# A change to a kernel

A Trainium2 kernel in raw Bass. Each change is traced through the code before it is run; then its result is given, and at the end why.

## The inputs

From the reference program:

~~~python
D_MODEL = 1024
BATCH = 1
SEQ = 512
DEPTH = 1
MLA_HEADS = 4
MLA_Q_RANK = 384
MLA_KV_RANK = 256
MLA_NOPE = 128
MLA_ROPE = 64
MLA_V = 128
ROPE_THETA = 10000.0
ATTN_BLOCK = 128
GLA_HEADS = 4
GLA_DK = 64
GLA_DV = 128
GLA_GATE_RANK = 16
GLA_GATE_NORM = 16.0
GLA_CHUNK = 64
MIX_WIDTH = MLA_HEADS * MLA_V + GLA_HEADS * GLA_DV
IN_SIZES = (MLA_Q_RANK, MLA_KV_RANK, MLA_ROPE,
            GLA_HEADS * GLA_DK, GLA_HEADS * GLA_DK, GLA_HEADS * GLA_DV,
            GLA_GATE_RANK, GLA_GATE_RANK, GLA_HEADS * GLA_DV)
IN_WIDTH = sum(IN_SIZES)
PEER_HEADS = 8
PEER_NKEYS = 128
PEER_EXPERTS = PEER_NKEYS * PEER_NKEYS
PEER_DKEY = 256
PEER_TOPK = 16
PEER_BLOCK = 128
NORM_EPS = 1e-6
kernel_name = 'hymba_mla_gla_peer_adaln_encoder'
_drawn_inputs = setup_inputs
def setup_inputs(seed: int = 0) -> dict:
    key = jax.random.key(seed)
    ks = jax.random.split(key, 32)
    L, D = DEPTH, D_MODEL
    nrm = lambda k, shape, fan: jax.random.normal(k, shape, jnp.float32) * (fan ** -0.5)
    gain = lambda k, shape: 1.0 + 0.05 * jax.random.normal(k, shape, jnp.float32)
    x = jax.random.normal(ks[0], (BATCH, SEQ, D), jnp.float32)
    c = jax.random.normal(ks[1], (BATCH, D), jnp.float32)
    offsets = jax.random.randint(ks[2], (BATCH, 1), 0, 1024, dtype=jnp.int32)
    positions = jnp.arange(SEQ, dtype=jnp.int32)[None, :] + offsets
    return {
        'x': x,
        'c': c,
        'positions': positions,
        'w_ada': 0.5 * nrm(ks[3], (L, D, 6 * D), D),
        'b_ada': 0.01 * jax.random.normal(ks[4], (L, 6 * D), jnp.float32),
        'g_pre_mix': gain(ks[5], (L, D)),
        'g_post_mix': gain(ks[6], (L, D)),
        'w_in': nrm(ks[7], (L, D, IN_WIDTH), D),
        'g_q_latent': gain(ks[8], (L, MLA_Q_RANK)),
        'w_q_up': nrm(ks[9], (L, MLA_Q_RANK, MLA_HEADS * (MLA_NOPE + MLA_ROPE)), MLA_Q_RANK),
        'g_kv_latent': gain(ks[10], (L, MLA_KV_RANK)),
        'w_kv_up': nrm(ks[11], (L, MLA_KV_RANK, MLA_HEADS * (MLA_NOPE + MLA_V)), MLA_KV_RANK),
        'w_gate_fwd': nrm(ks[12], (L, GLA_GATE_RANK, GLA_HEADS * GLA_DK), GLA_GATE_RANK),
        'b_gate_fwd': 0.1 * jax.random.normal(ks[13], (L, GLA_HEADS * GLA_DK), jnp.float32),
        'w_gate_bwd': nrm(ks[14], (L, GLA_GATE_RANK, GLA_HEADS * GLA_DK), GLA_GATE_RANK),
        'b_gate_bwd': 0.1 * jax.random.normal(ks[15], (L, GLA_HEADS * GLA_DK), jnp.float32),
        'g_gla_norm': gain(ks[16], (L, GLA_DV)),
        'w_out': nrm(ks[17], (L, MIX_WIDTH, D), MIX_WIDTH),
        'g_pre_ffn': gain(ks[18], (L, D)),
        'g_post_ffn': gain(ks[19], (L, D)),
        'w_peer_q': nrm(ks[20], (L, D, PEER_HEADS * PEER_DKEY), D),
        'sub_keys_1': nrm(ks[21], (L, PEER_NKEYS, PEER_DKEY // 2), PEER_DKEY // 2),
        'sub_keys_2': nrm(ks[22], (L, PEER_NKEYS, PEER_DKEY // 2), PEER_DKEY // 2),
        'expert_u': nrm(ks[23], (L, PEER_EXPERTS, D), D),
        'expert_v': nrm(ks[24], (L, PEER_EXPERTS, D), D),
    }
def setup_inputs(seed=0):
    import zlib
    import numpy as np
    out = dict(_drawn_inputs(seed))
    spreads = {}
    factors = {'g_q_latent': 4.312, 'g_post_ffn': 3.942}
    for name, (base, spread) in spreads.items():
        noise = np.random.default_rng([zlib.crc32(name.encode()), seed]).standard_normal(out[name].shape)
        drawn = base * np.exp(spread * noise) if base else spread * noise
        out[name] = __import__('jax').numpy.asarray(drawn.astype(out[name].dtype))
    for name, factor in factors.items():
        out[name] = (out[name] * factor).astype(out[name].dtype)
    return out
~~~

## The kernel

This version passes the check below. Parts that the changes do not touch are left out, as marked.

~~~python
import concourse.bass as bass
from concourse import mybir
from contextlib import ExitStack
P = 128
D, SEQ = 1024, 512
KD, NT = D // P, SEQ // P
Q_RANK, KV_RANK = 384, 256
MLA_H, NOPE, ROPE, DV = 4, 128, 64, 128
GLA_H, DK, CHUNK = 4, 64, 64
NCH = SEQ // CHUNK
GATE_RANK, GATE_NORM = 16, 16.0
PH, NKEYS, DKEY, TOPK = 8, 128, 256, 16
# ... lines 13 to 23 left out
N_MOD = 6 * KD
COL_B = 0
COL_GPM, COL_GQM, COL_GPF, COL_GQF = N_MOD, N_MOD + 8, N_MOD + 16, N_MOD + 24
COL_GQL = N_MOD + 32
COL_GKVL = COL_GQL + 3
COL_BG = COL_GKVL + 2
# ... lines 30 to 42 stand in the diff
O_CONST = O_COLS + NCOLS + (NCOLS & 1)
O_KEYS = O_CONST + NCONST
O_X = 1280
O_SMALL = O_X + NT * D
O_UP = 5600
O_W = O_UP + 5120
O_ADA = O_W + 8 * 1024
O_H1T = O_ADA + 8192
O_LAT = O_H1T + KD * SEQ
# ... lines 52 to 54 left out
O_R = O_KG + 2 * SEQ
O_VG = O_R + 4 * SEQ
O_GL = O_VG + 4 * SEQ
O_E = O_GL + SEQ
# ... lines 59 to 64 stand in the diff
O_FOUT = O_W
O_BC = O_H1T
O_SLOTS = [(O_ADA if b < 4 else O_LAT) + (b % 4) * 2 * D for b in range(NB)]
O_JUNK = O_LAT + 4 * 2 * D
O_H2 = O_GL
O_H2T = O_H2 + NT * D
# ... lines 71 to 77 stand in the diff
    ctx = ExitStack()
    with ctx:
        A = ctx.enter_context(nc.sbuf_tensor("arena", [P, SBUF_WORDS], f32))
        ps = ctx.enter_context(nc.psum_tensor("ps", [P, 8, 512], f32))
        def sem(name):
            return ctx.enter_context(nc.semaphore(name))
        def at(off, *shape):
            n = 1
            for s in shape:
                n *= s
            v = A[:, off:off + n]
            if len(shape) == 2:
                return v.rearrange("p (a b) -> p a b", a=shape[0])
            if len(shape) == 3:
                return v.rearrange("p (a b c) -> p a b c", a=shape[0], b=shape[1])
            return v
        cols = at(O_COLS, NCOLS)
        const = at(O_CONST, NCONST)
        ident, ones = const[:, K_ID:K_ID + P], const[:, K_ONES:K_ONES + P]
        tri = const[:, K_TRI:K_TRI + 2 * CHUNK].rearrange("p (d i) -> p d i", d=2)
        scan_keep = const[:, K_SCAN:K_SCAN + SEQ]
        iota = const[:, K_IOTA:K_IOTA + TOPK]
        keys = at(O_KEYS, 2, NKEYS)
        X = at(O_X, NT, D)
        small = at(O_SMALL, 224)
        mod = small[:, 0:N_MOD]
        ss, sd, rstd = small[:, 48:52], small[:, 52:56], small[:, 56:60]
# ... lines 105 to 107 left out
        smax = small[:, 160:176]
        eps = cols[:, COL_EPS:COL_EPS + 1]
        cact = at(O_E, D)
        craw = at(O_TAB, D)
# ... lines 112 to 124 stand in the diff
        tmp = at(O_TMP, 2, SEQ)
# ... lines 126 to 134 stand in the diff
        soft = at(O_W + 6144, 4, SEQ)
        qdec = at(O_H1T, 2, GLA_H, SEQ)
        kinv = at(O_ADA + 4096, 4, SEQ)
        kdecT = at(O_ADA + 6144, 4, SEQ)
        gtmp = at(O_END, 3, SEQ)
        kdec = at(O_ADA, 4, 2, 512)
        state = at(O_E, 4, 7 * 256)
        att = [at(O_QG, GLA_H, 512), at(O_LAT, GLA_H, 512)]
        gsq = at(O_TMP, 2, SEQ)
        grs = at(O_END, 2, SEQ)
        diag8 = at(O_E, 8, 512)
        bcast = at(O_BC, 4, D)
        wout = at(O_W, KD, D)
        h2, h2T = at(O_H2, NT, D), at(O_H2T, KD, SEQ)
        junk = at(O_JUNK, 1, D)
        yacc, ring = at(O_YACC, NT, D), [at(o, 2 * D) for o in O_SLOTS]
        wpq, qT = at(O_WQ, KD, DKEY), at(O_QT, 2, SEQ)
        fout = at(O_FOUT, NT, D)
# ... lines 153 to 168 left out
        etop = small_buf(NT * TOPK).rearrange("p (a b) -> p a b", a=NT)
        gates = small_buf(NT * TOPK).rearrange("p (a b) -> p a b", a=NT)
        adot = small_buf(NT * TOPK).rearrange("p (a b) -> p a b", a=NT)
        agelu = small_buf(NT * TOPK).rearrange("p (a b) -> p a b", a=NT)
# ... lines 173 to 188 stand in the diff
                                               sem("gate_exp"))
        vg_done, vg_evac = sem("vg_done"), sem("vg_evac")
        upq_done, up_act, up_dve = sem("upq_done"), sem("up_act"), sem("up_dve")
        s_done, max_ready, exp_done, prob_ready = (sem("s_done"), sem("max_ready"), sem("exp_done"),
# ... lines 193 to 217 left out
        def linker(eng, own):
            count = {}
            def tell(ins, s=own):
                count[s.name] = count.get(s.name, 0) + 1
                ins.then_inc(s, 1)
            def link(ins, s=own):
                tell(ins, s)
                eng.wait_ge(s, count[s.name])
            return tell, link
        def hold(eng, s, value):
# ... lines 228 to 262 stand in the diff
                load_win(n)
            sp.wait_ge(vg_done, NT)
            sp.wait_ge(kdec_ready, 8)
            sp.wait_ge(qdec_ready, 8)
            sp.dma_start(wout, wout_d).then_inc(wout_in, 16)
            sp.wait_ge(mix_ready, GLA_H)
            sp.dma_start(wpq, wpq_d[0]).then_inc(wpq_in, 16)
            with sp.Fori(1, PH) as h:
                sp.wait_ge(query_done, h * 2)
                sp.dma_start(wpq, wpq_d[bass.ds(h, 1)].rearrange("o p k n -> p (o k) n")).then_inc(wpq_in, 16)
            for t in range(NT):
                sp.wait_ge(out_ready, t + 1)
                sp.dma_start(out_d[t * P:(t + 1) * P, :], fout[:, t]).then_inc(out_written, 16)
            sp.wait_ge(out_written, 16 * NT)
        @block.gpsimd
        def _(pool):
            g = nc.gpsimd
            _, link = linker(pool, pool_step)
            for n in range(24):
                if n >= 4:
                    pool.wait_ge(ada_used, 2 * (n - 3))
                g.dma_start(ada[:, n % 4], ada_d[:, n, :, :]).then_inc(ada_in[n % 4], 16)
# ... lines 285 to 321 left out
            fetch(0)
            with pool.Fori(1, PH) as h:
                fetch(h)
        @block.scalar
# ... lines 326 to 363 stand in the diff
                act.wait_ge(z_read, i + 1)
                link(a.activation(soft[:, i], gate[:, i], ACT.Abs))
                link(a.activation(soft[:, i], soft[:, i], ACT.Exp, scale=-1.0))
                tell(a.activation(soft[:, i], soft[:, i], ACT.Ln, bias=1.0), gate_exp)
            for t in range(NT):
                act.wait_ge(vg_done, t + 1)
# ... lines 370 to 378 stand in the diff
                if i >= 1:
                    act.wait_ge(qdec_ready, 2 * i)
                    act.wait_ge(kdec_ready, 2 * i)
                tell(a.activation(gtmp[:, 0], gate[:, i], ACT.Exp, scale=1.0 / GATE_NORM), decay_dve)
                tell(a.activation(gtmp[:, 1], gate[:, i], ACT.Exp, scale=-1.0 / GATE_NORM), decay_ready)
                act.wait_ge(sums_ready, 2 * i + 2)
                tell(a.activation(gtmp[:, 2], tmp[:, i % 2], ACT.Exp, scale=1.0 / GATE_NORM), decay_ready)
                link(a.activation(edge[:, i], gate[:, i][:, (CHUNK - 1 if i < 2 else 0)::CHUNK], ACT.Exp,
                                  scale=1.0 / GATE_NORM), decay_dve)
            scale = (NOPE + ROPE) ** -0.5
            for n in range(16 + 2):
                if n < 16:
# ... lines 391 to 393 left out
                    tell(a.activation(prob[:, n % 4], ps[:, n % 4], ACT.Exp, scale=scale,
                                      bias=nmax[:, n:n + 1], accum_out=rsum[:, n:n + 1]), exp_done)
# ... lines 396 to 427 left out
            def square_y(t):
                act.wait_ge(y_done, t + 1)
                b0 = 2 * (t % 2)
                link(a.activation(junk[:, 0].rearrange("p (a b) -> p a b", a=2), ps[:, b0:b0 + 2], ACT.Square,
                                  accum_out=ss[:, t:t + 1]))
# ... lines 433 to 450 left out
            def copy_query(h, half):
# ... lines 452 to 454 left out
                a.activation(qT[:, half], ps[:, 4 + half], ACT.Copy).then_inc(query_evac, 1)
            def exp_top(h, t):
                act.wait_ge(topk_done, 4 * h + t + 1)
                a.activation(etop[:, t], tops[:, t], ACT.Exp, bias=nmx[:, t:t + 1],
                             accum_out=tsum[:, t:t + 1]).then_inc(topk_exp, 1)
            def pair(h, t, q):
# ... lines 461 to 467 left out
                for s in (2 * q, 2 * q + 1):
                    a.activation(wexp[:, t, s:s + 1], agelu[:, t, s:s + 1], ACT.Copy,
                                 scale=gates[:, t, s:s + 1]).then_inc(weight_done, 1)
                for s in (2 * q, 2 * q + 1):
# ... lines 472 to 475 left out
                    a.activation(dg[:, s % 4], ident, ACT.Copy,
                                 scale=wexp[:, t, s:s + 1]).then_inc(diag_ready, 1)
            def weigh(h, more):
                for t in range(NT):
                    for q in range(TOPK // 2):
                        first = isinstance(h, int) and h == 0 and t == 0
# ... lines 482 to 493 left out
            def last_tiles():
# ... lines 495 to 497 left out
                for half in range(2):
                    act.wait_ge(query_done, half + 1)
                    a.activation(qT[:, half, 2 * P:], ps[:, 4 + half, 2 * P:], ACT.Copy).then_inc(query_evac, 1)
            def square_sums(t):
                act.wait_ge(y_taken, NT * (PH - 1) + t + 1)
                link(a.activation(junk[:, 0], yacc[:, t], ACT.Square, accum_out=ss[:, t:t + 1]))
                link(a.activation(sd[:, t:t + 1], ss[:, t:t + 1], ACT.Sqrt, scale=1.0 / D, bias=eps),
# ... lines 505 to 517 left out
            with act.Fori(1, PH - 1) as h:
                weigh(h, True)
            weigh(PH - 1, False)
            square_sums(3)
# ... lines 522 to 559 stand in the diff
                pe.wait_ge(win_in[i % 8], 16 * (i // 8 + 1))
                w = wring[:, i % 8].rearrange("p (k m) -> p k m", k=2)
                for t in range(NT):
                    for kk in range(2):
                        k = 2 * j + kk
                        last = mm(ps[:, 4 + t], h1T[:, k, t * P:(t + 1) * P], w[:, kk], start=(k == 0),
                                  stop=(k == KD - 1), skip_group_check=True)
                    if j == 3:
                        last.then_inc(vg_done, 1)
            for u in range(16):
                if u == 0:
                    pe.wait_ge(lat_ready, 3)
# ... lines 572 to 581 stand in the diff
                    for k in range(2):
                        last = mm(ps[:, u % 4], wkvup[:, k, (u - 8) * P:(u - 7) * P], latT[:, 3 + k],
                                  start=(k == 0), stop=(k == 1))
                else:
                    for k in range(2):
                        last = mm(ps[:, u % 4], latT[:, 3 + k, (u - 12) * P:(u - 11) * P], wkvup[:, k, 512:1024],
                                  start=(k == 0), stop=(k == 1))
                last.then_inc(upq_done, 1)
            def scores(n):
# ... lines 591 to 596 left out
                mm(ps[:, n % 4], qn[:, h, q * P:(q + 1) * P], kn[:, h], start=True, stop=False)
                mm(ps[:, n % 4], qr[r:r + 64, h // 2, q * P:(q + 1) * P], krope[r:r + 64],
                   start=False, stop=True).then_inc(s_done, 1)
            def values(h):
                pe.wait_ge(pt_evac, 4 * h + 4)
                if h:
                    pe.wait_ge(o_evac, h)
# ... lines 604 to 610 stand in the diff
                scores(n)
            for n in range(16):
                pe.wait_ge(prob_ready, n + 1)
                if n >= 2:
                    pe.wait_ge(pt_evac, n - 1)
                for k in range(NT):
                    last = nc.tensor.transpose(ps[:, 4 + n % 2, k * P:(k + 1) * P],
                                               prob[:, n % 4, k * P:(k + 1) * P], ident)
                last.then_inc(pt_done, 1)
# ... lines 620 to 626 left out
            for i in range(4):
                for t in range(NT):
                    last = nc.tensor.transpose(ps[:, i, t * P:(t + 1) * P], kdecT[:, i, t * P:(t + 1) * P], ident)
                last.then_inc(kd_done, 1)
            for i in range(4):
# ... lines 632 to 641 left out
                for c in range(7):
                    cc = c if d == 0 else 7 - c
                    last = mm(ps[:, b0 + c // 2, (c % 2) * 256:(c % 2 + 1) * 256],
                              kdec[:, i, cc % 2, (cc // 2) * P:(cc // 2 + 1) * P],
                              vg[:, cc // 2, p * 256:(p + 1) * 256], start=True, stop=True)
                last.then_inc(ds_done, 1)
# ... lines 648 to 650 left out
            for d in range(2):
                for h in range(GLA_H):
                    i = d * 2 + h // 2
                    n = d * GLA_H + h
                    for t in range(NT):
                        for par in range(2):
                            k0 = t * P + par * 64
                            last = mm(ps[par * 64:par * 64 + 64, 4 + n // 2,
                                         (n % 2) * 256 + t * 64:(n % 2) * 256 + t * 64 + 64],
                                      kinv[:, i, k0:k0 + 64], qdec[:, d, h, k0:k0 + 64], start=True, stop=True)
                    last.then_inc(att_done, 1)
# ... lines 662 to 664 left out
            for h in range(GLA_H):
                p = h // 2
                for t in range(NT):
# ... lines 668 to 677 left out
                    for j, (o0, n, lhs, rhs) in enumerate(todo):
                        last = mm(ps[:, h, t * P + o0:t * P + o0 + n], lhs, rhs, start=(j == 0),
                                  stop=(j == len(todo) - 1), skip_group_check=True)
                last.then_inc(og_done, 1)
            for h in range(GLA_H):
                pe.wait_ge(gsq_ready, h + 1)
                mm(ps[:, 4 + h], ones, gsq[:, h % 2], start=True, stop=True).then_inc(gss_done, 1)
            for u in range(8):
                pe.wait_ge(diag_cols, u + 1)
                pe.wait_ge(gsd_ready, u % 4 + 1) if u < 4 else pe.wait_ge(bc_evac, u - 3)
                mm(ps[:, 4 + u % 4], ones, diag8[:, u], start=True, stop=True).then_inc(bc_done, 1)
# ... lines 689 to 691 left out
            def project_out(t):
# ... lines 693 to 699 left out
                last.then_inc(y_done, 1)
            def transpose_h2(t):
# ... lines 702 to 708 left out
                last.then_inc(h2T_done, 1)
            def first_head(t0, t1):
                pe.wait_ge(h2T_evac, 2 * t1)
                for half in range(2):
                    for k in range(KD):
                        last = mm(ps[:, 4 + half, t0 * P:t1 * P], wpq[:, k, half * P:(half + 1) * P],
                                  h2T[:, k, t0 * P:t1 * P], start=(k == 0), stop=(k == KD - 1))
                    if t0 == 2:
                        last.then_inc(query_done, 1)
                if t0 < 2:
                    last.then_inc(first_query, 1)
# ... lines 720 to 727 left out
            def tile_scores(t):
                for half in range(2):
                    c0 = (t % 2) * 256 + half * P
                    last = mm(ps[:, 6 + t // 2, c0:c0 + P], qT[:, half, t * P:(t + 1) * P], keys[:, half],
                              start=True, stop=True)
                last.then_inc(scores_done, 1)
            def query(h, half):
# ... lines 735 to 738 left out
                for k in range(KD):
                    last = mm(ps[:, 4 + half], wpq[:, k, half * P:(half + 1) * P], h2T[:, k],
                              start=(k == 0), stop=(k == KD - 1))
                last.then_inc(query_done, 1)
# ... lines 743 to 748 left out
            def expert_sums(h, t, s0=0, s1=TOPK):
                for s in range(s0, s1):
# ... lines 751 to 754 left out
                    for half in range(2):
                        last = mm(ps[:, 2 * (t % 2) + half], dg[:, s % 4],
                                  ring[(t * TOPK + s) % NB][:, D + half * 512:D + (half + 1) * 512],
                                  start=(s == 0), stop=(s == TOPK - 1))
                    last.then_inc(slot_summed, 1)
# ... lines 760 to 792 left out
                expert_head(h, True)
            expert_head(PH - 1, False)
        @block.vector
# ... lines 796 to 802 stand in the diff
            for k, (buf, quarter) in enumerate(((turn, 0.25), (ang, 0.0))):
                link(v.tensor_scalar(red, ang, 1.0 / TWO_PI, quarter, ALU.mult, ALU.add))
                link(v.tensor_scalar(red, red, ROUND, ROUND, ALU.add, ALU.subtract))
                src = ang
                for part in (PI_A, PI_B, PI_C):
                    link(v.scalar_tensor_tensor(out=buf, in0=red, scalar=-part, in1=src, op0=ALU.mult, op1=ALU.add))
# ... lines 809 to 847 stand in the diff
                link(v.reciprocal(tmp[:, j], tmp[:, j]))
                for k in range(k0, k1):
                    dve.wait_ge(proj_act, k + 1)
                    tell(v.tensor_tensor(latT[:, k], latT[:, k], tmp[:, j], ALU.mult), lat_ready)
            reduce_mods(16, 24)
            dve.wait_ge(ada_used, N_MOD)
            rest = slice(2 * KD, N_MOD)
            link(v.tensor_tensor(mod[:, rest], mod[:, rest], cols[:, rest], ALU.add))
            link(v.tensor_tensor(mod[:, GT1:GT1 + KD], mod[:, GT1:GT1 + KD], cols[:, COL_GQM:COL_GQM + KD], ALU.mult))
            link(v.scalar_tensor_tensor(out=mod[:, SC2:SC2 + KD], in0=mod[:, SC2:SC2 + KD], scalar=1.0,
                                        in1=cols[:, COL_GPF:COL_GPF + KD], op0=ALU.add, op1=ALU.mult))
            link(v.tensor_tensor(mod[:, GT2:GT2 + KD], mod[:, GT2:GT2 + KD], cols[:, COL_GQF:COL_GQF + KD], ALU.mult),
                 mods_ready)
            for i in range(4):
                dve.wait_ge(z_done, i + 1)
                tell(v.tensor_scalar(gate[:, i], ps[:, 4 + i], cols[:, COL_BG + i:COL_BG + i + 1], None, ALU.add),
                     z_read)
            for i in range(4):
                dve.wait_ge(gate_exp, i + 1)
# ... lines 867 to 873 stand in the diff
                if i >= 2:
                    dve.wait_ge(decay_ready, 2 * (i - 1))
                gc = gate[:, i].rearrange("p (c j) -> p c j", c=NCH)
                at_end = CHUNK - 1 if i < 2 else 0
                link(v.tensor_tensor(tmp[:, i % 2].rearrange("p (c j) -> p c j", c=NCH),
                                     gc[:, :, at_end:at_end + 1].to_broadcast([P, NCH, CHUNK]), gc, ALU.subtract),
                     sums_ready)
            def decayed_queries(i):
                dve.wait_ge(decay_dve, 2 * i + 2)
                for hh in range(2):
                    rows = slice(64 * hh, 64 * hh + 64)
# ... lines 885 to 891 stand in the diff
                    dve.wait_ge(s_done, n + 1)
                    link(v.reduce_max(smax[:, n:n + 1], ps[:, n % 4], AX.X))
                    link(v.tensor_scalar(nmax[:, n:n + 1], smax[:, n:n + 1], -scale, None, ALU.mult), max_ready)
                m = n - 1
                if 0 <= m < 16:
                    dve.wait_ge(exp_done, m + 1)
                    link(v.reciprocal(rinv[:, m:m + 1], rsum[:, m:m + 1]))
                    tell(v.tensor_scalar(prob[:, m % 4], prob[:, m % 4], rinv[:, m:m + 1], None, ALU.mult),
# ... lines 900 to 905 left out
            for i in range(4):
                dve.wait_ge(kd_done, i + 1)
                tell(v.tensor_copy(kdec[64:P, i, 1], ps[64:P, i]), kd_dve)
            for i in range(4):
                dve.wait_ge(ds_done, i + 1)
                b0 = 4 if i % 2 == 0 else 0
                for c in range(7):
                    add = ps[:, b0 + c // 2, (c % 2) * 256:(c % 2 + 1) * 256]
# ... lines 914 to 922 left out
            for n in range(8):
                d, h = n // GLA_H, n % GLA_H
                dve.wait_ge(att_done, (n | 1) + 1)
                for par in range(2):
                    rows = slice(64 * par, 64 * par + 64)
# ... lines 928 to 960 left out
            def topk_stage(h, t, k):
                step = [2 * k]
                def link(ins, alone=False):
                    step[0] += 1
                    ins.then_inc(topk_step, 1)
                    value = (4 * h + t) * (2 * STAGES - 1) + step[0]
                    if alone:
                        hold(dve, topk_step, value)
                    else:
                        dve.wait_ge(topk_step, value)
# ... lines 971 to 1016 left out
                else:
                    link(v.scalar_tensor_tensor(out=eidx[:, t], in0=sel[:, 0], scalar=float(NKEYS), in1=sel[:, 1],
                                                op0=ALU.mult, op1=ALU.add))
                    v.tensor_scalar(nmx[:, t:t + 1], tops[:, t, 0:1], -1.0, None, ALU.mult).then_inc(topk_done, 1)
            def finish_gates(h, t):
                dve.wait_ge(topk_exp, 4 * h + t + 1)
                v.reciprocal(tinv[:, t:t + 1], tsum[:, t:t + 1]).then_inc(tinv_done, 1)
                dve.wait_ge(tinv_done, 4 * h + t + 1)
                v.tensor_scalar(gates[:, t], etop[:, t], tinv[:, t:t + 1], None, ALU.mult).then_inc(gates_ready, 1)
            def take_sums(h, t):
# ... lines 1027 to 1033 left out
                else:
                    v.tensor_tensor(y, y, sums, ALU.add).then_inc(y_taken, 1)
            def dot(h, t, s):
                b = (t * TOPK + s) % NB
                dve.wait_ge(rows_in[b], 16 * (h * (GROUP // NB) + (t * TOPK + s) // NB + 1))
                v.tensor_tensor_reduce(out=ring[b][:, 0:D], in0=ring[b][:, 0:D], in1=h2[:, t], scale=1.0,
                                       scalar=0.0, op0=ALU.mult, op1=ALU.add,
                                       accum_out=adot[:, t, s:s + 1]).then_inc(dots_done, 1)
# ... lines 1042 to 1093 left out
def kernel(x, c, positions, w_ada, b_ada, g_pre_mix, g_post_mix, w_in, g_q_latent, w_q_up,
           g_kv_latent, w_kv_up, w_gate_fwd, b_gate_fwd, w_gate_bwd, b_gate_bwd, g_gla_norm,
           w_out, g_pre_ffn, g_post_ffn, w_peer_q, sub_keys_1, sub_keys_2, expert_u, expert_v):
    import numpy as np
# ... lines 1098 to 1100 left out
    f = np.float32
    def feature_cols(vec):
        return np.asarray(vec).reshape(-1, P).T
    def k_major(w, n):
        return np.asarray(w).reshape(-1, P, w.shape[-1]).transpose(1, 0, 2)
    p = np.arange(P)
    inv = np.float64(THETA) ** (-(p % 32) / 32.0)
    sign = np.where(p % 64 < 32, -1.0, 1.0)
    own = np.stack([inv, sign, np.full(P, EPS)], 1).astype(f)
    j, i = (p % 64)[:, None], np.arange(CHUNK)[None]
    const = np.concatenate([np.eye(P), np.ones((P, P)), j <= i, j >= i,
# ... lines 1112 to 1141 stand in the diff
    wgate = np.zeros((2 * GATE_RANK, 2, 2, P), f)
    wgate[:GATE_RANK, 0] = np.asarray(w_gate_fwd)[0].reshape(GATE_RANK, 2, P)
    wgate[GATE_RANK:, 1] = np.asarray(w_gate_bwd)[0].reshape(GATE_RANK, 2, P)
    wpq = np.asarray(w_peer_q)[0].reshape(KD, P, PH, DKEY).transpose(2, 1, 0, 3)
# ... lines 1146 to 1152 stand in the diff
    aps = [nc.dram_tensor(f"in_{k}", a.shape, mb.dt.from_np(a.dtype), kind="ExternalInput").ap()
           for k, a in ins.items()]
    out = nc.dram_tensor("out_y", (SEQ, D), mb.dt.float32, kind="ExternalOutput").ap()
    build(nc, *aps, out)
    r = run_bass_kernel_spmd(nc, [{f"in_{k}": a for k, a in ins.items()}], core_ids=[0])
    return r.results[0]["out_y"].reshape(1, SEQ, D)
~~~

## The check

Each version is built for the chip and then run in the instruction-level simulator with its race detector on. The run must end, and the outputs must be finite and agree with the reference within bounds. A version can fail by a data race, a semaphore race, a deadlock, NaN or inf, wrong values, a read of memory that it has not written, or a refusal by the build. The simulator fills memory that was never written with NaN and refuses most reads of bytes that still belong to an earlier tile.

## Change 1, to the kernel above

~~~diff
--- before.py
+++ after.py
@@ -30,13 +30,13 @@
 COL_GGLA = COL_BG + 4
 COL_INV, COL_SIGN, COL_EPS = COL_GGLA + 1, COL_GGLA + 2, COL_GGLA + 3
 NCOLS = COL_EPS + 1
-SC1, SH1, GT1, SC2, SH2, GT2 = (k * KD for k in range(6))
+GT1, SC2, SH2, GT2 = (k * KD for k in range(2, 6))
 MOD_ORDER = (1, 0, 2, 4, 3, 5)
 K_ID, K_ONES, K_TRI, K_SCAN, K_IOTA = 0, P, 2 * P, 3 * P, 3 * P + SEQ
 NCONST = K_IOTA + TOPK
-IN_TILES = 16
+IN_TILES = 14
 IN_CHUNKS = IN_TILES + 4
-CQ, CKV, KR, KRS, QG, KG, GL, RG = 0, 3, 5, 6, 7, 9, 11, 12
+CQ, CKV, KRG, QG, KG, RG = 0, 3, 5, 6, 8, 10
 NB = 8
 GROUP = NT * TOPK
 O_COLS = 0
@@ -59,6 +59,7 @@
 O_TAB = O_E + 7 * 1024
 O_TMP = O_TAB + 2 * SEQ
 O_END = O_TMP + 2 * SEQ
+O_PERM = O_END + 3 * SEQ
 SBUF_WORDS = 53200
 O_YACC = O_UP
 O_DIAG = O_YACC + NT * D
@@ -71,7 +72,7 @@
 O_TOPK = O_H2T + KD * SEQ
 O_QT = 50128
 O_WQ = SBUF_WORDS - 2048
-def build(nc, x_d, c_d, pos_d, ada_d, cols_d, const_d, keys_d, win_d, wqup_d, wkvup_d, wgate_d,
+def build(nc, x_d, c_d, pos_d, ada_d, cols_d, const_d, keys_d, win_d, perm_d, wqup_d, wkvup_d, wgate_d,
           wout_d, wpq_d, uv_d, out_d):
     f32, u32, i32 = mybir.dt.float32, mybir.dt.uint32, mybir.dt.int32
     ACT, ALU, AX = mybir.ActivationFunctionType, mybir.AluOpType, mybir.AxisListType
@@ -112,13 +113,15 @@
         xn = at(O_E + D, NT, D)
         ada = at(O_ADA, 4, 2, D)
         wring = at(O_W, 8, 1024)
-        wqup, wkvup = at(O_UP, 3, 8, P), at(O_UP + 3072, 2, 1024)
+        wqup, wkvup = at(O_UP, 3, 6, P), at(O_UP + 3072, 2, 1024)
         h1T = at(O_H1T, KD, SEQ)
         latT = at(O_LAT, 5, SEQ)
         krope = at(O_KROPE, SEQ)
         qgT, kgT = at(O_QG, 2, SEQ), at(O_KG, 2, SEQ)
         rT, vg = at(O_R, 4, SEQ), at(O_VG, NT, SEQ)
-        glT = at(O_GL, SEQ)
+        krgT = at(O_GL, SEQ)
+        perm = at(O_PERM, 3 * P)
+        swap_q, dup_k, swap_k = (perm[:, k * P:(k + 1) * P] for k in range(3))
         qn, qr, kn, vm = (at(O_E, 4, SEQ), at(O_E + 2048, 2, SEQ), at(O_E + 3072, 4, SEQ),
                           at(O_E + 5120, NT, SEQ))
         cos_t, sin_t = at(O_TAB, SEQ), at(O_TAB + SEQ, SEQ)
@@ -126,9 +129,7 @@
         latsq = at(O_E + D, 5, SEQ)
         wgate = at(O_END, 2, 2, P)
         turned = at(O_END + 512, 2, SEQ)
-        pos_i = at(O_H1T, SEQ)
-        ang = at(O_H1T + SEQ, SEQ)
-        turn = at(O_H1T + 2 * SEQ, SEQ)
+        pos_i, ang, turn = (at(O_VG + k * SEQ, SEQ) for k in range(3))
         prob, probT = at(O_ADA, 4, SEQ), at(O_ADA + 2048, NT, SEQ)
         mixT = at(O_UP, 8, SEQ)
         gate = at(O_W + 4096, 4, SEQ)
@@ -173,16 +174,17 @@
         wexp = small_buf(NT * TOPK).rearrange("p (a b) -> p a b", a=NT)
         nmx, tsum, tinv = small_buf(NT), small_buf(NT), small_buf(NT)
         dg, onehot = at(O_DIAG, 4, P), at(O_DIAG + 4 * P, 2, TOPK, TOPK)
-        small_in, x_in, up_in = sem("small_in"), [sem(f"x_in{t}") for t in range(NT)], sem("up_in")
+        c_in, small_in, x_in, up_in = sem("c_in"), sem("small_in"), [sem(f"x_in{t}") for t in range(NT)], sem("up_in")
         ada_in, ada_used = [sem(f"ada_in{k}") for k in range(4)], sem("ada_used")
         win_in = [sem(f"win_in{k}") for k in range(8)]
         wout_in, wpq_in = sem("wout_in"), sem("wpq_in")
         dve_step, act_step, pool_step = sem("dve_step"), sem("act_step"), sem("pool_step")
         c_act, ms_ready, xn_ready = sem("c_act"), sem("ms_ready"), sem("xn_ready")
         xT_done, mod1_ready, mods_ready = sem("xT_done"), sem("mod1_ready"), sem("mods_ready")
-        h1_act, h1_dve = sem("h1_act"), sem("h1_dve")
+        x_read, h1_ready, pos_in = sem("x_read"), sem("h1_ready"), sem("pos_in")
+        kr_done, kr_read = sem("kr_done"), sem("kr_read")
         angles, tables = sem("angles"), sem("tables")
-        proj_act, proj_dve = sem("proj_act"), sem("proj_dve")
+        proj_act = sem("proj_act")
         lat_done, sq_ready, ss_done, ss_read = (sem("lat_done"), sem("sq_ready"), sem("ss_done"),
                                                 sem("ss_read"))
         lat_ready, z_done, z_read, gate_exp = (sem("lat_ready"), sem("z_done"), sem("z_read"),
@@ -228,35 +230,35 @@
             eng.wait_ge(s, value)
             if not isinstance(value, int):
                 eng.nop(nofuse=True)
-        act_tiles = [i for i in range(IN_TILES) if i not in (KR, KRS)]
-        def wait_tile_evacuated(pe, i):
-            if i in (KR, KRS):
-                pe.wait_ge(proj_dve, 1 + (i == KRS))
+        def wait_unit_evacuated(pe, u):
+            if u in (6, 7):
+                pe.wait_ge(up_dve, 2 * (u - 5))
             else:
-                pe.wait_ge(proj_act, act_tiles.index(i) + 1)
-        def wait_unit_evacuated(pe, u):
-            if 4 <= u < 8:
-                pe.wait_ge(up_dve, u - 3)
-            else:
-                pe.wait_ge(up_act, u + 1 if u < 4 else u - 3)
+                pe.wait_ge(up_act, u + 1 if u < 6 else u - 1)
         block = ctx.enter_context(nc.Block())
         @block.sync
         def _(sp):
-            sp.dma_start(cols, cols_d).then_inc(small_in, 16)
-            sp.dma_start(const, const_d).then_inc(small_in, 16)
-            sp.dma_start(craw, c_d.partition_broadcast(P)).then_inc(small_in, 16)
-            sp.dma_start(pos_i.bitcast(i32), pos_d.partition_broadcast(P)).then_inc(small_in, 16)
-            for t in range(NT):
+            def load_x(t):
                 sp.dma_start(X[:, t], x_d[t * P:(t + 1) * P, :]).then_inc(x_in[t], 16)
             def load_win(n):
                 if n >= 8:
-                    sp.wait_ge(lat_done, n - 7)
+                    sp.wait_ge(lat_done, 1 if n < 12 else n - 7)
                 sp.dma_start(wring[:, n % 8], win_d[:, n, :]).then_inc(win_in[n % 8], 16)
-            sp.wait_ge(ada_used, 8)
-            for n in range(8):
+            sp.dma_start(craw, c_d.partition_broadcast(P)).then_inc(c_in, 16)
+            load_x(0)
+            load_x(1)
+            sp.dma_start(const, const_d).then_inc(small_in, 16)
+            sp.dma_start(cols, cols_d).then_inc(small_in, 16)
+            load_x(2)
+            load_x(3)
+            load_win(0)
+            for n in range(1, 8):
+                sp.wait_ge(ada_used, min(4 * n - 2, 16))
                 load_win(n)
+            sp.dma_start(pos_i.bitcast(i32), pos_d.partition_broadcast(P)).then_inc(pos_in, 16)
             sp.dma_start(keys, keys_d).then_inc(up_in, 16)
-            sp.dma_start(wgate[0:32], wgate_d).then_inc(up_in, 16)
+            sp.dma_start(perm, perm_d).then_inc(up_in, 16)
+            sp.dma_start(wgate[64:96], wgate_d).then_inc(up_in, 16)
             sp.dma_start(wqup, wqup_d).then_inc(up_in, 16)
             sp.dma_start(wkvup, wkvup_d).then_inc(up_in, 16)
             for n in range(8, IN_CHUNKS):
@@ -326,38 +328,38 @@
         def _(act):
             a = nc.scalar
             tell, link = linker(act, act_step)
-            act.wait_ge(small_in, 64)
+            act.wait_ge(c_in, 16)
             link(a.activation(cact, craw, ACT.Silu), c_act)
             for t in range(NT):
                 act.wait_ge(x_in[t], 16)
-                tell(a.activation(xn[:, t], X[:, t], ACT.Square, accum_out=ss[:, t:t + 1]))
-            act.wait_ge(act_step, NT)
-            link(a.activation(sd, ss, ACT.Sqrt, scale=1.0 / D, bias=eps), ms_ready)
-            act.wait_ge(angles, 2)
-            tell(a.activation(cos_t, turn, ACT.Sin), tables)
-            tell(a.activation(sin_t, ang, ACT.Sin, scale=cols[:, COL_SIGN:COL_SIGN + 1]), tables)
-            act.wait_ge(xT_done, 1)
-            act.wait_ge(mod1_ready, 1)
-            act.wait_ge(tables, 2)
-            for d in range(4):
-                tell(a.activation(h1T[:, d], ps[:, d], ACT.Identity, scale=mod[:, SC1 + d:SC1 + d + 1],
-                                  bias=mod[:, SH1 + d:SH1 + d + 1]), h1_act)
+                if t == 0:
+                    act.wait_ge(small_in, 32)
+                link(a.activation(xn[:, t], X[:, t], ACT.Square, accum_out=ss[:, t:t + 1]))
+                link(a.activation(sd[:, t:t + 1], ss[:, t:t + 1], ACT.Sqrt, scale=1.0 / D, bias=eps), ms_ready)
+            for d in range(KD):
+                act.wait_ge(xT_done, d + 1)
+                act.wait_ge(mod1_ready, d + 1)
+                tell(a.activation(h1T[:, d], ps[:, 4 + d % 4], ACT.Identity, scale=mod[:, 2 * d:2 * d + 1],
+                                  bias=mod[:, 2 * d + 1:2 * d + 2]), h1_ready)
             def proj_copy(i, out, **kw):
                 act.wait_ge(lat_done, i + 1)
-                tell(a.activation(out, ps[:, i % 4] if out.shape[0] == P else ps[0:32, i % 4],
-                                  kw.pop("func", ACT.Copy), **kw), proj_act)
+                tell(a.activation(out, ps[:, i % 4], kw.pop("func", ACT.Copy), **kw), proj_act)
             for i in range(5):
                 act.wait_ge(lat_done, i + 1)
                 tell(a.activation(latsq[:, i], ps[:, i % 4], ACT.Square), sq_ready)
                 proj_copy(i, latT[:, i], scale=cols[:, COL_GQL + i:COL_GQL + i + 1])
+                if i == 3:
+                    act.wait_ge(angles, 2)
+                    tell(a.activation(cos_t, turn, ACT.Sin), tables)
+                    tell(a.activation(sin_t, ang, ACT.Sin, scale=cols[:, COL_SIGN:COL_SIGN + 1]), tables)
+            proj_copy(KRG, krgT)
             for j in range(2):
                 proj_copy(QG + j, qgT[:, j], scale=DK ** -0.5)
-            for j in range(2):
-                proj_copy(KG + j, kgT[:, j])
             for j, rank in enumerate((Q_RANK, KV_RANK)):
                 act.wait_ge(ss_done, j + 1)
                 tell(a.activation(tmp[:, j], ps[:, 4 + j], ACT.Sqrt, scale=1.0 / rank, bias=eps), ss_read)
-            proj_copy(GL, glT[0:32])
+            for j in range(2):
+                proj_copy(KG + j, kgT[:, j])
             for j in range(4):
                 proj_copy(RG + j, rT[:, j], func=ACT.Silu)
             for i in range(4):
@@ -370,9 +372,10 @@
                 tell(a.activation(vg[:, t], ps[:, 4 + t], ACT.Copy), vg_evac)
             act.wait_ge(mods_ready, 1)
             act.wait_ge(ss_read, 2)
-            for u in (0, 1, 2, 3, 8, 9, 10, 11, 12, 13, 14, 15):
+            act.wait_ge(lat_ready, 5)
+            for u in (0, 1, 2, 3, 4, 5, 8, 9, 10, 11, 12, 13, 14, 15):
                 act.wait_ge(upq_done, u + 1)
-                dst = qn[:, u] if u < 4 else kn[:, u - 8] if u < 12 else vm[:, u - 12]
+                dst = qn[:, u] if u < 4 else tmp[:, u - 4] if u < 6 else kn[:, u - 8] if u < 12 else vm[:, u - 12]
                 tell(a.activation(dst, ps[:, u % 4], ACT.Copy), up_act)
             def decays(i):
                 act.wait_ge(sums_ready, 2 * i + 1)
@@ -522,38 +525,52 @@
         @block.tensor
         def _(pe):
             mm = nc.tensor.matmul
-            pe.wait_ge(small_in, 64)
+            pe.wait_ge(small_in, 32)
             for t in range(NT):
                 pe.wait_ge(xn_ready, t + 1)
-                for d in range(KD):
-                    last = nc.tensor.transpose(ps[:, d, t * P:(t + 1) * P], xn[:, t, d * P:(d + 1) * P], ident)
-            last.then_inc(xT_done, 1)
-            pe.wait_ge(h1_act, 4)
-            pe.wait_ge(h1_dve, 4)
+                for d in range(4):
+                    last = nc.tensor.transpose(ps[:, 4 + d, t * P:(t + 1) * P], xn[:, t, d * P:(d + 1) * P], ident)
+                    if t == NT - 1:
+                        last.then_inc(xT_done, 1)
+            for k in range(KD):
+                pe.wait_ge(h1_ready, k + 1)
+                if k < 4:
+                    for t in range(NT):
+                        last = nc.tensor.transpose(ps[:, 4 + k, t * P:(t + 1) * P],
+                                                   xn[:, t, (k + 4) * P:(k + 5) * P], ident)
+                    last.then_inc(xT_done, 1)
+                pe.wait_ge(win_in[k // 2], 16)
+                w = wring[:, k // 2].rearrange("p (k m) -> p k m", k=2)
+                for i in range(4):
+                    last = mm(ps[:, i], w[:, k % 2, i * P:(i + 1) * P], h1T[:, k], start=(k == 0),
+                              stop=(k == KD - 1), skip_group_check=True)
+                    if k == KD - 1:
+                        last.then_inc(lat_done, 1)
             def proj_tile(i):
                 pe.wait_ge(win_in[i % 8], 16 * (i // 8 + 1))
-                if i >= 4:
-                    wait_tile_evacuated(pe, i - 4)
+                pe.wait_ge(proj_act, i - 3)
                 w = wring[:, i % 8].rearrange("p (k m) -> p k m", k=KD)
-                rows = 32 if i == GL else P
                 for k in range(KD):
-                    last = mm(ps[0:rows, i % 4], w[:, k, 0:rows], h1T[:, k], start=(k == 0), stop=(k == KD - 1))
+                    last = mm(ps[:, i % 4], w[:, k], h1T[:, k], start=(k == 0), stop=(k == KD - 1))
                 last.then_inc(lat_done, 1)
-                return last
-            for i in range(7):
-                proj_tile(i)
+            proj_tile(4)
+            proj_tile(5)
             for j, (k0, k1) in enumerate(((0, 3), (3, 5))):
                 pe.wait_ge(sq_ready, k1)
                 for k in range(k0, k1):
                     last = mm(ps[:, 4 + j], ones, latsq[:, k], start=(k == k0), stop=(k == k1 - 1))
                 last.then_inc(ss_done, 1)
+            proj_tile(6)
+            pe.wait_ge(up_in, 80)
+            pe.wait_ge(proj_act, KRG + 1)
+            for j, m in enumerate((dup_k, swap_k)):
+                mm(ps[:, 6 + j], m[0:ROPE], krgT[0:ROPE], start=True, stop=True).then_inc(kr_done, 1)
             for i in range(7, IN_TILES):
                 proj_tile(i)
-            pe.wait_ge(up_in, 64)
-            wait_tile_evacuated(pe, GL)
             pe.wait_ge(ss_read, 2)
+            pe.wait_ge(kr_read, 2)
             for i in range(4):
-                mm(ps[:, 4 + i], wgate[0:32, i // 2, i % 2], glT[0:32], start=True, stop=True).then_inc(z_done, 1)
+                mm(ps[:, 4 + i], wgate[64:96, i // 2, i % 2], krgT[64:96], start=True, stop=True).then_inc(z_done, 1)
             pe.wait_ge(z_read, 4)
             for j in range(4):
                 i = IN_TILES + j
@@ -572,10 +589,13 @@
                 if u == 8:
                     pe.wait_ge(lat_ready, 5)
                 if u < 4:
-                    wait_tile_evacuated(pe, IN_TILES - 4 + u)
+                    pe.wait_ge(proj_act, IN_TILES - 1 - (IN_TILES - 1 - u) % 4 + 1)
                 else:
                     wait_unit_evacuated(pe, u - 4)
-                if u < 8:
+                if 6 <= u < 8:
+                    wait_unit_evacuated(pe, u - 2)
+                    last = mm(ps[:, u % 4], swap_q, tmp[:, u - 6], start=True, stop=True)
+                elif u < 6:
                     for k in range(3):
                         last = mm(ps[:, u % 4], wqup[:, k, u], latT[:, k], start=(k == 0), stop=(k == 2))
                 elif u < 12:
@@ -604,7 +624,7 @@
                 for k in range(NT):
                     last = mm(ps[:, 6], vm[:, k, h * P:(h + 1) * P], probT[:, k], start=(k == 0), stop=(k == 3))
                 last.then_inc(o_done, 1)
-            pe.wait_ge(up_act, 12)
+            pe.wait_ge(up_act, 14)
             pe.wait_ge(rope_ready, 3)
             pe.wait_ge(vg_evac, NT)
             for n in range(3):
@@ -796,7 +816,36 @@
         def _(dve):
             v = nc.vector
             tell, link = linker(dve, dve_step)
-            dve.wait_ge(small_in, 64)
+            def reduce_mods(n0, n1):
+                for n in range(n0, n1):
+                    dve.wait_ge(ada_in[n % 4], 16 * (n // 4 + 1))
+                    for j in range(2):
+                        m = 2 * n + j
+                        tell(v.tensor_tensor_reduce(out=ada[:, n % 4, j], in0=ada[:, n % 4, j], in1=cact,
+                                                    scale=1.0, scalar=0.0, op0=ALU.mult, op1=ALU.add,
+                                                    accum_out=mod[:, m:m + 1]), ada_used)
+            def normalise(t):
+                dve.wait_ge(ms_ready, t + 1)
+                link(v.reciprocal(rstd[:, t:t + 1], sd[:, t:t + 1]))
+                tell(v.tensor_scalar(xn[:, t], X[:, t], rstd[:, t:t + 1], None, ALU.mult), xn_ready)
+            def first_mods(k):
+                reduce_mods(k, k + 1)
+                dve.wait_ge(ada_used, 2 * k + 2)
+                link(v.tensor_tensor(mod[:, 2 * k:2 * k + 2], mod[:, 2 * k:2 * k + 2], cols[:, 2 * k:2 * k + 2], ALU.add))
+                link(v.scalar_tensor_tensor(out=mod[:, 2 * k:2 * k + 1], in0=mod[:, 2 * k:2 * k + 1], scalar=1.0,
+                                            in1=cols[:, COL_GPM + k:COL_GPM + k + 1], op0=ALU.add, op1=ALU.mult),
+                     mod1_ready)
+            dve.wait_ge(c_act, 1)
+            dve.wait_ge(small_in, 32)
+            normalise(0)
+            first_mods(0)
+            normalise(1)
+            normalise(2)
+            first_mods(1)
+            normalise(3)
+            for k in range(2, KD):
+                first_mods(k)
+            dve.wait_ge(pos_in, 16)
             link(v.tensor_copy(ang, pos_i.bitcast(i32)))
             link(v.tensor_scalar(ang, ang, cols[:, COL_INV:COL_INV + 1], None, ALU.mult))
             red = turned[:, 0]
@@ -809,39 +858,14 @@
                     src = buf
                 link(v.tensor_scalar(buf, buf, HALF_PI if k == 0 else 0.0, PI_MAX, ALU.add, ALU.min))
                 link(v.tensor_scalar(buf, buf, -PI_MAX, None, ALU.max), angles)
-            def reduce_mods(n0, n1):
-                for n in range(n0, n1):
-                    dve.wait_ge(ada_in[n % 4], 16 * (n // 4 + 1))
-                    for j in range(2):
-                        m = 2 * n + j
-                        tell(v.tensor_tensor_reduce(out=ada[:, n % 4, j], in0=ada[:, n % 4, j], in1=cact,
-                                                    scale=1.0, scalar=0.0, op0=ALU.mult, op1=ALU.add,
-                                                    accum_out=mod[:, m:m + 1]), ada_used)
-            dve.wait_ge(c_act, 1)
-            reduce_mods(0, 1)
-            dve.wait_ge(ms_ready, 1)
-            link(v.reciprocal(rstd, sd))
-            for t in range(NT):
-                tell(v.tensor_scalar(xn[:, t], X[:, t], rstd[:, t:t + 1], None, ALU.mult), xn_ready)
-            reduce_mods(1, 8)
-            dve.wait_ge(ada_used, 16)
-            link(v.tensor_tensor(mod[:, 0:16], mod[:, 0:16], cols[:, 0:16], ALU.add))
-            link(v.scalar_tensor_tensor(out=mod[:, SC1:SC1 + KD], in0=mod[:, SC1:SC1 + KD], scalar=1.0,
-                                        in1=cols[:, COL_GPM:COL_GPM + KD], op0=ALU.add, op1=ALU.mult),
-                 mod1_ready)
-            dve.wait_ge(xT_done, 1)
-            for d in range(4, 8):
-                tell(v.tensor_scalar(h1T[:, d], ps[:, d], mod[:, SC1 + d:SC1 + d + 1],
-                                     mod[:, SH1 + d:SH1 + d + 1], ALU.mult, ALU.add), h1_dve)
             reduce_mods(8, 12)
-            def rotate(out, straight, swapped, done, first, read):
-                dve.wait_ge(done, first)
-                link(v.tensor_tensor(turned[:, 0], ps[:, straight], cos_t, ALU.mult), read)
-                dve.wait_ge(done, first + 1)
-                link(v.tensor_tensor(turned[:, 1], ps[:, swapped], sin_t, ALU.mult), read)
+            def rotate(out, straight, swapped, read):
+                link(v.tensor_tensor(turned[:, 0], straight, cos_t, ALU.mult), read)
+                link(v.tensor_tensor(turned[:, 1], swapped, sin_t, ALU.mult), read)
                 link(v.tensor_tensor(out, turned[:, 0], turned[:, 1], ALU.add), rope_ready)
             dve.wait_ge(tables, 2)
-            rotate(krope, KR % 4, KRS % 4, lat_done, KR + 1, proj_dve)
+            dve.wait_ge(kr_done, 2)
+            rotate(krope, ps[:, 6], ps[:, 7], kr_read)
             reduce_mods(12, 16)
             for j, (k0, k1) in enumerate(((0, 3), (3, 5))):
                 dve.wait_ge(ss_read, j + 1)
@@ -867,7 +891,8 @@
                 link(v.scalar_tensor_tensor(out=gate[:, i], in0=gate[:, i], scalar=0.0, in1=soft[:, i],
                                             op0=ALU.min, op1=ALU.subtract))
             for pair in range(2):
-                rotate(qr[:, pair], 2 * pair, 2 * pair + 1, upq_done, 5 + 2 * pair, up_dve)
+                dve.wait_ge(upq_done, 7 + pair)
+                rotate(qr[:, pair], tmp[:, pair], ps[:, 2 + pair], up_dve)
             def running_sums(i):
                 g_i = gate[:, i] if i < 2 else gate[:, i][:, ::-1]
                 link(v.tensor_tensor_scan(g_i, scan_keep, g_i, 0.0, ALU.mult, ALU.add), sums_ready)
@@ -885,7 +910,7 @@
                     tell(v.tensor_tensor(qdec[rows, i // 2, 2 * (i % 2) + hh], qgT[rows, i % 2], gtmp[rows, 0],
                                          ALU.mult), qdec_ready)
             dve.wait_ge(vg_done, NT)
-            dve.wait_ge(proj_act, len(act_tiles))
+            dve.wait_ge(proj_act, IN_TILES)
             scale = (NOPE + ROPE) ** -0.5
             for n in range(16 + 2):
                 if n < 16:
@@ -1112,30 +1137,34 @@
                             np.broadcast_to(np.arange(SEQ) % CHUNK != 0, (P, SEQ)),
                             np.broadcast_to(np.arange(TOPK), (P, TOPK))], 1).astype(f)
     b6 = np.asarray(b_ada)[0].reshape(6, D)
-    cols = np.concatenate([feature_cols(b6[m]) for m in MOD_ORDER]
+    mods = [feature_cols(b6[m]) for m in MOD_ORDER]
+    cols = np.concatenate([np.stack(mods[:2], 2).reshape(P, 2 * KD)] + mods[2:]
                           + [feature_cols(g[0]) for g in (g_pre_mix, g_post_mix, g_pre_ffn, g_post_ffn)]
                           + [feature_cols(g_q_latent[0]), feature_cols(g_kv_latent[0]),
                              feature_cols(b_gate_fwd[0]), feature_cols(b_gate_bwd[0]),
                              feature_cols(g_gla_norm[0]), own], 1)
     ada = np.asarray(w_ada)[0].reshape(D, 6, KD, P)[:, list(MOD_ORDER)]
+    ada = np.concatenate([ada[:, :2].transpose(0, 2, 1, 3).reshape(D, 2 * KD, P),
+                          ada[:, 2:].reshape(D, 4 * KD, P)], 1)
     ada = ada.reshape(D, 24, 2, P).transpose(3, 1, 2, 0)
     w = np.asarray(w_in)[0]
     sizes = (Q_RANK, KV_RANK, ROPE, GLA_H * DK, GLA_H * DK, GLA_H * DV, GATE_RANK, GATE_RANK, GLA_H * DV)
     at = np.concatenate([[0], np.cumsum(sizes)])
     cq, ckv, kr, qg, kg, vg, gf, gb, r = (w[:, at[n]:at[n + 1]] for n in range(9))
-    krs = np.concatenate([kr[:, 32:], kr[:, :32]], 1)
-    pad = np.zeros((D, P - 2 * GATE_RANK), f)
-    tiles = np.concatenate([cq, ckv, kr, kr, krs, krs, qg, kg, gf, gb, pad, r], 1)
+    pad = np.zeros((D, P - ROPE - 2 * GATE_RANK), f)
+    tiles = np.concatenate([cq, ckv, kr, gf, gb, pad, qg, kg, r], 1)
+    first, vals = (m.reshape(4, 2, P, 512).transpose(2, 0, 1, 3).reshape(P, 4, 1024)
+                   for m in (tiles[:, :4 * P], vg))
     tiles = tiles.reshape(KD, P, IN_TILES, P).transpose(1, 2, 0, 3).reshape(P, IN_TILES, KD * P)
-    vals = vg.reshape(4, 2, P, 512).transpose(2, 0, 1, 3).reshape(P, 4, 1024)
+    tiles = np.concatenate([first, tiles[:, 4:]], 1)
+    a, b = np.arange(P)[:, None], np.arange(P)[None]
+    other = b - b % 64 + (b + 32) % 64
+    perm = np.concatenate([a == other, a == b % 64, a == (b + 32) % 64], 1).astype(f)
     win = np.concatenate([tiles, vals], 1)
     wq = np.asarray(w_q_up)[0].reshape(Q_RANK, MLA_H, NOPE + ROPE)
     nope, rp = wq[:, :, :NOPE], wq[:, :, NOPE:]
-    rps = np.concatenate([rp[:, :, 32:], rp[:, :, :32]], 2)
-    units = [nope[:, h] for h in range(4)]
-    for pair in range(2):
-        units += [m[:, 2 * pair:2 * pair + 2].reshape(Q_RANK, P) for m in (rp, rps)]
-    wqup = np.stack(units, 1).reshape(3, P, 8, P).transpose(1, 0, 2, 3)
+    units = [nope[:, h] for h in range(4)] + [rp[:, 2 * k:2 * k + 2].reshape(Q_RANK, P) for k in range(2)]
+    wqup = np.stack(units, 1).reshape(3, P, 6, P).transpose(1, 0, 2, 3)
     wkv = np.asarray(w_kv_up)[0].reshape(KV_RANK, MLA_H, NOPE + DV)
     wkv = np.concatenate([wkv[:, :, :NOPE].reshape(KV_RANK, 512), wkv[:, :, NOPE:].reshape(KV_RANK, 512)], 1)
     wkvup = k_major(wkv, 1024)
@@ -1146,7 +1175,7 @@
     keys = np.stack([np.asarray(sub_keys_1)[0].T, np.asarray(sub_keys_2)[0].T], 1)
     uv = np.concatenate([np.asarray(expert_u)[0], np.asarray(expert_v)[0]], 1)
     ins = dict(x=np.asarray(x)[0], c=np.asarray(c)[0], pos=np.asarray(positions)[0], ada=ada, cols=cols,
-               const=const, keys=keys, win=win, wqup=wqup, wkvup=wkvup, wgate=wgate,
+               const=const, keys=keys, win=win, perm=perm, wqup=wqup, wkvup=wkvup, wgate=wgate,
                wout=k_major(np.asarray(w_out)[0], D), wpq=wpq, uv=uv)
     ins = {k: np.ascontiguousarray(a) for k, a in ins.items()}
     nc = bacc.Bacc("TRN2", target_bir_lowering=False, num_devices=1)
~~~

### Trace

**Step 1. Hunks in order.**
- Constants: `IN_TILES` 16 to 14, `IN_CHUNKS` 20 to 18, one tile `KRG` (kr, both gate ranks, padding) replaces KR, KRS and GL. `O_PERM` is added.
- Buffers: `wqup` has 6 units; `krgT`, `perm`, `swap_q`, `dup_k`, `swap_k` are new; `pos_i`, `ang`, `turn` move to `O_VG`.
- Semaphores: `c_in`, `pos_in`, `h1_ready`, `kr_done`, `kr_read` appear; `proj_dve`, `h1_act`, `h1_dve` go.
- SP: new load order; `load_win` waits `lat_done` at 1 for n < 12, else n-7.
- Scalar: per-tile `Sqrt`, all eight h1T writes from banks 4 to 7, new copy order, q rope units into `tmp`.
- Tensor: transposes in banks 4 to 7 interleaved with k-major matmuls into banks 0 to 3; permutation matmuls; gate matmuls on partitions 64:96.
- Vector: norms interleaved with mods; new `rotate`.
- Host: new layouts for cols, ada, win, perm, wqup.

**Step 2. Host layouts.** Tiles run cq 0-2, ckv 3-4, krg 5, qg 6-7, kg 8-9, r 10-13, which agrees with the constants. `first` gives chunk n the rows k = 2n and 2n+1, 512 columns each; the tensor code reads `wring[:, k // 2]` with `w[:, k % 2, ...]`, a match. The mods are interleaved in `ada` and `cols` alike, so columns 2d and 2d+1 hold scale and shift. `dup_k` selects row b%64 and `swap_k` row (b+32)%64. `swap_q` at b = 70 selects 64+38 = 102, the other half of its own group. All three agree with the removed host swaps.

**Step 3. Does the front end order its banks?** On the last t, each d of 0..3 increments `xT_done`, making 4. The scalar engine reads bank 4+d after `xT_done` d+1 and increments `h1_ready`. The tensor engine waits `h1_ready` k+1 before transposing block k+4 into bank 4+k, so `xT_done` reaches 8. At k = 7 the four matmuls each increment `lat_done`. The `act.wait_ge(xT_done, d + 1)` and `pe.wait_ge(h1_ready, k + 1)` pair closes the reuse.

**Step 4. Projection and rope counts.** `proj_act` rises in tile order 0..13. Tile 4 waits for 1 and reuses bank 0; tile 13 waits for 10 and reuses the bank of tile 9. kr uses banks 6 and 7, and `pe.wait_ge(kr_read, 2)` precedes the gate matmuls there. The gate operands both start at partition 64, a row-group boundary permitted by the Trainium skill's TensorE page. `up_in` receives five DMAs, 80, which is the wait. The `angles` wait in the scalar loop depends on the norms, the mods and `pos_in`; the latter follows `ada_used` 16, which eight `first_mods` supply. No cycle arises.

**Step 5. Is weight slot 3 free when chunk 11 arrives?** SP runs

`sp.wait_ge(lat_done, 1 if n < 12 else n - 7)`

For n = 8, 9, 10 the slots are 0, 1, 2, last read at k = 1, 3, 5. All of those matmuls precede the first `lat_done` increment, and matmuls complete in program order. For n = 11 the slot is 3, which holds k = 6 and 7. The order at k = 7 is i = 0, 1, 2, 3, and `lat_done` = 1 follows i = 0 alone. Matmuls i = 1, 2, 3 still read `w[:, 1, ...]` of slot 3. SP can issue chunk 11 with the same value 1. Its predecessors on the queue do not order it after those reads: no wait for them lies between. This is an unordered DMA write against tensor reads. In time the DMA may well land after the reads, but nothing guarantees it.

**Step 6. Where do the value-weight chunks now sit?** The value loop uses `i = IN_TILES + j`, so i = 14, 15, 16, 17 and slots i % 8 = 6, 7, 0, 1. Before the change they were 16..19 in slots 0..3. The ring starts at `O_W` with 1024 words a slot, so slots 6 and 7 are words `O_W + 6144` to `O_W + 8192`. The unchanged line

`soft = at(O_W + 6144, 4, SEQ)`

is 4 × 512 = 2048 words on precisely those slots. `gate` at `O_W + 4096` covers slots 4 and 5, chunks 12 and 13, whose tiles finish before the gate matmuls; that part is safe.

**Step 7. Does any wait separate `soft` from chunks 14 and 15?** SP loads chunk 14 after `lat_done` 7 and chunk 15 after 8, well before the gates. The tensor engine reads them after `pe.wait_ge(z_read, 4)`. The scalar engine runs

`act.wait_ge(z_read, i + 1)` then `link(a.activation(soft[:, i], gate[:, i], ACT.Abs))`

At i = 0 it needs only `z_read` 1, and writes words 6144..6655, the k = 0 half of chunk 14. The first value matmul reads those words after `z_read` 4. At i = 1 the k = 1 half is written, and at i = 2 and 3 chunk 15. The scalar engine waits for `vg_done` only after this whole loop, and the printed tensor lines wait for no `gate_exp` before the value matmuls. Neither side is ordered with the other. The i = 0 write becomes eligible before the tensor read does, so the weights are also likely to be replaced by softplus intermediates. The DMA writes of chunks 14 and 15 are likewise not ordered with the scalar writes: the scalar engine never waits on `win_in` for them, and the tensor engine's wait for chunk 14 comes after the gate matmuls.

**Step 8. Remaining places.** Rope units 6 and 7 read `tmp` after `wait_unit_evacuated(pe, u - 2)`, which is `up_act` 5 or 6, the evacuations of units 4 and 5. The scalar engine overwrites `tmp` only after `lat_ready` 5, when the reciprocals have been consumed. With `wpq` at `SBUF_WORDS - 2048`, `perm` may share words late, but `mix_ready` comes long after its last use. The left-out lines that could count `ms_ready` cannot be judged.

**Step 9. Weighing.** Two faults are found. Chunk 11 against the k = 7 matmuls is met first, if ordering rather than timing is judged. `soft` over the chunks 14 and 15 is unordered on every schedule and overlaps closely in time; wrong values would follow from it, but the conflicting accesses come first. The forecast is a data race in SBUF.

Verdict before the run: it fails with a data race (chance of passing: 3 in 100).

### Result

The version failed with a data race.

~~~text
RaceCondition: Single-core race (core 0)
WRITE(arena) without proper synchronization with prior op READ(arena) which is PE instruction #62, but this WRITE is only synchronized with PE instructions through #61. The current op is SDMA packets on HWDGE queue of SP (qSPDynamicHW) engines 0,1,2,3,4,5,6,7,8,9,10,11,12,13,14,15 (#24 on engine 0).
Prior Instruction I-2818 :  PE Matmult out=[dt.float32@ps_set+512:[[4096, 128], [1, 512]]] in=[dt.float32@arena_set+30688:[[53200, 128], [1, 512]], dt.float32@arena_set+14432:[[53200, 128], [1, 128]]] start_tensor_calc=False stop_tensor_calc=True tile_size=(128, 128) tile_position=(0, 0)  update:S[lat_done]++1
Current Instruction I-87 :  SP DMACopy wait:S[lat_done]>=1 out=[dt.float32@arena_set+13792:[[53200, 128], [1, 1024]]] in=[dt.float32@in_win_set+11264:[[18432, 128], [1, 1024]]] queue=qSPDynamicHW mode=Copy oob_is_err=True cce_op=AluOpType.bypass single_packet=False ant_dge_precooked=True  update:S[win_in3]+=16
~~~

## Trying a fix

Step 5 found it: I-87 is chunk 11, writing slot 3 (words 13792 on) at `lat_done` 1, unordered after I-2818, matmul i = 1 of k = 7, reading word 14432. Steps 6 and 7 found `soft` on slots 6 and 7; slots 2 and 3 take no value chunk.

~~~diff
--- before.py
+++ after.py
@@ -134,5 +134,5 @@
         mixT = at(O_UP, 8, SEQ)
         gate = at(O_W + 4096, 4, SEQ)
-        soft = at(O_W + 6144, 4, SEQ)
+        soft = at(O_W + 2048, 4, SEQ)
         qdec = at(O_H1T, 2, GLA_H, SEQ)
         kinv = at(O_ADA + 4096, 4, SEQ)
@@ -243,5 +243,5 @@
             def load_win(n):
                 if n >= 8:
-                    sp.wait_ge(lat_done, 1 if n < 12 else n - 7)
+                    sp.wait_ge(lat_done, 1 if n < 11 else n - 7)
                 sp.dma_start(wring[:, n % 8], win_d[:, n, :]).then_inc(win_in[n % 8], 16)
             sp.dma_start(craw, c_d.partition_broadcast(P)).then_inc(c_in, 16)
~~~

Chunk 11 now waits for `lat_done` 4, the last k = 7 matmul, and chunks 8 to 10 keep their sufficient wait. `soft` takes `O_W + 2048` to `O_W + 4096`, last read by tiles 10 and 11, which precede `z_done`; the value chunks use slots 6, 7, 0 and 1, and `wout` comes after `qdec_ready` 8. No count or space total changes. The risk left is a hidden fault in left-out lines, such as a stale semaphore count; a pass is likely. Chance of passing: 83 in 100.

The patched version passed the check.

The check passed with both hunks, which bears out `1 if n < 11` for the reported pair; a chip was not tried. The patch cures that fault. The `soft` move follows from steps 6 and 7, but no run tested it alone. Only chunk 11's release at count 1 is given up. Instead of the move, a scalar wait for `vg_done` before the `Abs` loop would order it; that was not run.

## Why change 1 failed

The deciding rule is in the code: a wait value must cover every reader of the slot. Before the change one tile read each slot, so `n - 7` covered it. The second fault, which no message shows, has its own rule: a buffer laid over ring slots needs an order against every chunk that passes through them. The value chunks were in slots 0 to 3 before, clear of `soft`. The Trainium skill's architecture page calls unsynchronised access to one memory a real hazard, so a chip is exposed too; whether the DMA would really land before those reads was not run.

The trace in hindsight. The forecast of a data race in SBUF was right. Step 5 decided it, with chunk 11, slot 3 and the k = 7 matmuls i = 1, 2, 3. The second fault, in steps 6 and 7, follows from the printed lines, but no run reported it; the patched version lacks it, because `soft` now lies on slots 2 and 3, which tiles 10 and 11 have finished with before the gate matmuls. Step 8 on `perm` against `wpq` is hedged there, and the patched version's run raised no report. Nor did it on the left-out lines that could count `ms_ready`.

To carry over. When a tile-by-tile matmul loop becomes k-major and its semaphore counts only the final round, recheck for each ring slot which count covers its last reader; and when the chunk count shifts ring positions, recheck every buffer laid over those slots.
